# A change to a kernel

A Trainium2 kernel in raw Bass. Each change is traced through the code before it is run; then its result is given, and at the end why.

## The inputs

From the reference program:

~~~python
D_MODEL = 1024
BATCH = 1
SEQ = 512
DEPTH = 1
LRU_WIDTH = D_MODEL * 5 // 4
LRU_HEADS = 10
LRU_HEAD_DIM = LRU_WIDTH // LRU_HEADS
LRU_C = 8.0
LRU_CONV = 4
POOL_WIDTH = D_MODEL
POOL_WINDOWS = (2, 4, 8, 16)
POOL_GROUPS = len(POOL_WINDOWS)
POOL_GROUP_DIM = POOL_WIDTH // POOL_GROUPS
N_BRANCHES = 2
IN_WIDTH = LRU_WIDTH + POOL_WIDTH + N_BRANCHES * D_MODEL
D_FF = D_MODEL * 11 // 4
FFN_CONV = 3
RMS_EPS = 1e-6
SSM_WIDTH = 512
SSM_GROUP = 16
SSM_GROUPS = SSM_WIDTH // SSM_GROUP
SSM_STATE = 64
ATT_HEADS = 8
ATT_HEAD_DIM = 64
ATT_WIDTH = ATT_HEADS * ATT_HEAD_DIM
KV_LATENT = 128
IDX_HEADS = 4
IDX_HEAD_DIM = 64
TOPK_MAX = 256
Q_BLOCK = 128
FFN_HIDDEN = ((-(-8 * D_MODEL // 3) + 255) // 256) * 256
IN_SIZES = (SSM_WIDTH, ATT_WIDTH, KV_LATENT, IDX_HEADS * IDX_HEAD_DIM, IDX_HEAD_DIM, IDX_HEADS, D_MODEL, D_MODEL)
D_IN = sum(IN_SIZES)
EPS = 1e-6
_drawn_inputs = setup_inputs
def setup_inputs(seed=0):
    out = dict(first_inputs(seed))
    for name, value in second_inputs(seed + 1).items():
        if name != "x":
            out[name + "_2"] = value
    return out
def setup_inputs(seed=0):
    import zlib
    import numpy as np
    out = dict(_drawn_inputs(seed))
    spreads = {}
    factors = {'b_gate': 8.0,
     'ba_f': 8.0,
     'bx_f': 8.0,
     'ba_b': 8.0,
     'bx_b': 8.0,
     'b_pool': 8.0,
     'conv_f_b': 7.528,
     'b_mod_2': 5.779,
     'norm1_g_2': 8.0,
     'ssm_a_re_2': 64.0,
     'ssm_a_im_2': 64.0,
     'ssm_log_dt_2': 64.0,
     'ssm_b_re_2': 64.0,
     'ssm_b_im_2': 64.0,
     'ssm_c_re_2': 64.0,
     'ssm_c_im_2': 64.0,
     'b_ssm_glu_2': 46.898,
     'kv_norm_g_2': 8.0,
     'idx_k_norm_g_2': 8.0,
     'norm2_g_2': 3.892}
    for name, (base, spread) in spreads.items():
        noise = np.random.default_rng([zlib.crc32(name.encode()), seed]).standard_normal(out[name].shape)
        drawn = base * np.exp(spread * noise) if base else spread * noise
        out[name] = jnp.asarray(drawn.astype(out[name].dtype))
    for name, factor in factors.items():
        out[name] = (out[name] * factor).astype(out[name].dtype)
    return out
~~~

## The kernel

This version passes the check below. Parts that the changes do not touch are left out, as marked.

~~~python
from contextlib import ExitStack
import numpy as np
import concourse.bass as bass
from concourse import mybir
F32 = mybir.dt.float32
F32R = mybir.dt.float32r
ALU = mybir.AluOpType
ACT = mybir.ActivationFunctionType
S = 512
UB = 8
NRAW = 4
NHI = 4
# ... lines 13 to 35 left out
SMALL = [("t0", 20), ("t1", 20), ("t2", 20), ("t3", 20), ("half8", 20), ("neg8", 20), ("mag", 16),
         ("pc", 144), ("ps", 144), ("dt", 16), ("ang", 16), ("kk", 16), ("rr", 16), ("lre", 16),
         ("lim", 16), ("den", 16), ("ta", 16), ("tb", 16), ("cre", 16), ("cim", 16),
         ("mod", 48), ("gs1", 8), ("gs2", 8), ("r1", 4), ("r2", 4), ("r", 28), ("wi", 16), ("m8", 8),
         ("need", 1), ("nm", 16), ("rsm", 16), ("lami", 80), ("ckr", 64), ("cki", 64),
         ("mag4", 16), ("sh", 8)]
SOFF = {}
_o = 0
for _n, _c in SMALL:
    SOFF[_n] = _o
    _o += _c
NSML = _o
PARTS = {"p": "pool", "i": "lru_in", "l": "lru", "m": "pmix", "b": "bb", "g": "ga"}
_count = dict.fromkeys(PARTS, 0)
MIX = []
for _c in "pgigigppppmpiliilgpiilmmlipmggmmimmlblbglbilbblbblb":
    MIX.append((PARTS[_c], _count[_c]))
    _count[_c] += 1
FIRST_IN = [("w_in", 0), ("w_in", 10), ("w_in", 1), ("w_in", 11)]
FIRST_UP = [("w_up", 0), ("w_up", 22), ("w_up", 1), ("w_up", 23)]
FIRST_IN_2 = [("w_in_2", 0), ("w_in_2", 1), ("w_in_2", 2), ("w_in_2", 3)]
FIRST_FFN_2 = [("w_ffn_gate_2", 0), ("w_ffn_up_2", 0), ("w_ffn_gate_2", 1), ("w_ffn_up_2", 1)]
SOFTPLUS_AT = 0
EARLY_HEAD = 3
NMB, NMC = 5, 10
SHIFT_UNITS = [*range(133, 137), *range(181, 185)]
def mod_home(u):
    return ("mb", u % NMB) if u < 24 else ("mc", (u - 24) % NMC)
ORDER = (
    "dgsgsggssgsgdggdsgdggdgggsgsgsgsgssddgsggggsggggdgudsgggdsgdggdgugddggdguggdddugugduggugdg"
    "gdgdgddgggdsgggguddgddddggggugdguuduuudduddduuuudduuuddddduuuuauddudddudduuddddagaauaaaaaa"
# ... lines 67 to 72 stand in the diff
          ("t", 2), ("c", 2), ("b", 3), ("o", 1), ("t", 3), ("c", 3), ("o", 2), ("o", 3)]
CONSTS = {2: ("p", 0), 4: ("b", 0), 6: ("c", 0), 8: ("t", 0), 10: ("b", 1), 12: ("c", 1), 14: ("t", 1),
          16: ("b", 2), 18: ("c", 2), 20: ("t", 2), 22: ("b", 3), 23: ("c", 3), 24: ("t", 3)}
TURNS = {6: ("b", 0), 9: ("c", 0), 12: ("b", 1), 15: ("c", 1), 18: ("b", 2), 21: ("c", 2),
         23: ("b", 3), 26: ("c", 3)}
TABS = {"bt": (0, 1024), "tt": (1024, 512), "cs": (1536, 1024), "cp": (2560, 1024)}
class Book:
    def __init__(self):
        self.events, self.gone, self.home, self.before, self.real = {}, {}, {}, {}, False
    def note(self, name, event):
        if self.real:
            assert self.events[name] == event, name
        else:
            assert name not in self.events, name
            self.events[name] = event
    def free(self, name, event):
        if not self.real:
            self.gone.setdefault(name, []).append(event)
    def at(self, *name):
        return self.events[name] if self.real else self.events.get(name, (None, 0))
    def freed(self, *name):
        most = {}
        for b in self.before[name]:
            for sem, n in self.gone[b] if self.real else self.gone.get(b, ()):
                if n > most.get(id(sem), (sem, 0))[1]:
# ... lines 98 to 102 left out
    def tick(self, name=None, *freed):
        self.n += self.by
        if name:
            self.book.note(name, (self.sem, self.n))
        self.release(*freed)
        return self.sem, self.by
# ... lines 109 to 113 left out
    def now(self):
        return self.sem, self.n
class Eng:
    def __init__(self, eng):
        self.eng, self.seen = eng, {}
    def wait_ge(self, *events):
        for sem, value in events:
            if value > self.seen.get(id(sem), 0):
                self.seen[id(sem)] = value
                self.eng.wait_ge(sem, value)
class Counting:
# ... lines 125 to 128 left out
    reciprocal = memset = max = match_replace = tensor_tensor_reduce = done
class Units:
    def __init__(self, depth, made=0):
        self.blocks, self.next, self.depth = 0, made, depth
# ... lines 133 to 144 left out
class Kit:
    def __init__(self, nc, top, x_d, w_d, mod_d, cond_d, vec_d, cst_d, edge_d, ssm_d, uk_d, spill_d,
                 tab_d, xs_d, out_d):
        self.nc = nc
        self.x_d, self.w_d, self.mod_d, self.vec_d, self.cst_d, self.edge_d = (
            x_d, w_d, mod_d, vec_d, cst_d, edge_d)
# ... lines 151 to 155 left out
        self.at, self.freed = book.at, book.freed
        def sig(name, by=1):
            s = Sig(book, top.enter_context(nc.semaphore(name)), by)
            self.sigs.append(s)
            return s
        self.sigs = []
        self.pe_done, self.act_done = sig("pe_done"), sig("act_done")
        self.dve_done, self.pool_done = sig("dve_done"), sig("pool_done")
        self.w_hi, self.w_neg = sig("w_hi"), sig("w_neg")
        self.w_lo = [sig(f"w_lo{i}", 16) for i in range(NLO)]
        self.raw_in = [sig(f"raw_in{i}", 16) for i in range(NRAW)]
        self.mod_in = [sig(f"mod_in{i}", 16) for i in range(NMB + NMC)]
        self.x_out = [sig(f"x_out{i}", 16) for i in range(8)]
        self.x_in = [sig(f"x_in{i}", 16) for i in range(8)]
        self.cond_in = sig("cond_in", 16)
        self.gain_in, self.raw_part = sig("gain_in", 16), sig("raw_part", 16)
        self.vec_in, self.ident_in, self.tri_in, self.edge_in = (
            sig(n, 16) for n in ("vec_in", "ident_in", "tri_in", "edge_in"))
        self.ssm_in, self.uk_in, self.ki_in = (sig(n, 16) for n in ("ssm_in", "uk_in", "ki_in"))
        self.st_in = [sig(f"st_in{i}", 16) for i in range(4)]
        self.tab_out = {n: sig(f"{n}_out", 16) for n in TABS}
        self.tab_in = [sig(f"tab_in{q}", 16) for q in range(4)]
        self.gate_io = [sig(f"gate_io{i}", 16) for i in range(16)]
        self.y_out = [sig(f"y_out{i}", 16) for i in range(2)]
        def sb(name, shape, dt=F32):
            return top.enter_context(nc.sbuf_tensor(name, shape, dt))
        self.banks = [top.enter_context(nc.psum_tensor(f"ps{i}", [128, S], F32))[:, :]
# ... lines 183 to 191 stand in the diff
        self.whi = sb("whi", [128, NHI, UB * 128], F32R)
        self.wlo = sb("wlo", [128, NLO, UB * 128], F32R)
        self.base = (nc.sbuf_base + 31) // 32 * 32
        assert self.base % row == 0
# ... lines 196 to 201 stand in the diff
        return self.vec[:, VOFF[name] + j:VOFF[name] + j + n]
    def sm(self, name, j=0, n=1):
        if name == "lamr":
            return self.lams[:, j:j + n]
        return self.sml[:, SOFF[name] + j:SOFF[name] + j + n]
    def place(self, i, n):
        if (i, n) not in self.made:
            self.made[i, n] = [self.nc.alloc_sbuf_tensor_at(
                f"pl_{k}{i}_{n}", [128, n * S], t, offset=self.base + 4 * S * i)[:, :]
                for k, t in (("f", F32), ("r", F32R))]
        return self.made[i, n]
    def sb(self, *name):
        return self.place(*self.book.home[name])[0]
    def sr(self, *name):
        return self.place(*self.book.home[name])[1]
    def powers(self):
        return self.sb("scp")[:, 0:1280].rearrange("p (c k i n) -> p c k i n", c=2, k=5, i=4)
    def ps(self, *name):
        return self.banks[self.bank[name]]
# ... lines 221 to 226 stand in the diff
        return self.sm("r", 4 * ROOTS.index(3 if n == "g" else n) + t, cols)
def layout(k):
    home, before = k.book.home, k.book.before
    free = [(i, None) for i in range(k.slots)]
    def put(name, i, n, old):
        assert name not in home, name
        home[name] = (i, n)
        before[name] = [o for o in dict.fromkeys(old) if o is not None]
    def take(*name):
        i, old = free.pop(0)
        put(name, i, 1, [old])
    def run(names, n, top=False):
        have = dict(free)
        i = next(i for i in sorted(have, reverse=top) if all(i + j in have for j in range(n)))
        free[:] = [f for f in free if not i <= f[0] < i + n]
        if len(names) == 1:
            put(names[0], i, n, [have[i + j] for j in range(n)])
        else:
            w = n // len(names)
            for j, name in enumerate(names):
                put(name, i + w * j, w, [have[i + w * j + q] for q in range(w)])
    def give(*name):
        i, n = home[name]
        free.extend((i + j, name) for j in range(n))
    def pair(*name):
# ... lines 252 to 428 left out
    def dsa():
# ... lines 430 to 433 left out
        take("sq", "ki", 0)
        yield
        yield
        give("sq", "ki", 0)
# ... lines 438 to 443 left out
        for t in (3, 2, 1):
# ... lines 445 to 449 left out
            for rnd in (2, 5, 8, 11, 14):
                if t == 3 and rnd == 2:
                    take("ck")
                    take("sq", "ck", 0)
                if t == 3 and rnd == 5:
                    give("sq", "ck", 0)
# ... lines 456 to 460 left out
                if t == 2 and rnd == 2:
                    for i in range(4):
                        take("vt", i)
                    give("ck")
# ... lines 465 to 567 left out
def tensor_engine(k, T):
    at, sb, sr, sm, done = k.at, k.sb, k.sr, k.sm, k.pe_done
    queries = k.queries
    matmul, transpose = T.eng.matmul, T.eng.transpose
    free = [(i, None) for i in range(NBANK)]
    ready = set()
    warm = 0
# ... lines 575 to 578 left out
        k.book.before[tile] = [old] if old else []
# ... lines 580 to 583 left out
    def block(tile, kk, pair, out, start, stop):
# ... lines 585 to 596 left out
        mm = matmul(out, wh, sr(pair, kk, "lo"), start=False, stop=stop)
        if stop or j == UB - 1:
            mm.then_inc(*done.tick(tile if stop else None))
# ... lines 600 to 638 left out
    def sums(norms, m, first=0, last=7):
# ... lines 640 to 642 left out
        for i, n in enumerate(norms):
            T.wait_ge(at("sq", n, m) if m == last and n != 1 else at("sq_part", n, m))
            for t in range(4):
                c = 4 * i + t
                mm = matmul(b[:, c:c + 1], sb("sq", n, m)[:, 128 * t:128 * t + 128], k.ones[:, 0:1],
                            start=m == first and c == 0, stop=m == last and c == 4 * len(norms) - 1)
            mm.then_inc(*done.tick(None, ("sq", n, m)))
# ... lines 650 to 652 left out
    def sums_of(n, rows):
        b = take("sums", n)
        T.wait_ge(at("sq", n, 0))
        for t in range(4):
            mm = matmul(b[:, t:t + 1], sb("sq", n, 0)[0:rows, 128 * t:128 * t + 128],
                        k.ones[0:rows, 0:1], start=True, stop=True)
        mm.then_inc(*done.tick(("sums", n), ("sq", n, 0)))
        give("sums", n)
    def shift_cols(i):
        b = take("shift_cols", i)
        T.wait_ge(at("shift_sum", i))
        for n in range(4):
            mm = matmul(b[:, n:n + 1], sb("shift", i)[:, 128 * n:128 * n + 128], k.ones[:, 0:1],
                        start=n == 0, stop=n == 3)
        mm.then_inc(*done.tick(("shift_cols", i), ("shift", i)))
        give("shift_cols", i)
    def sums_once(*norms):
        b = take("sums", norms[0])
        for i, n in enumerate(norms):
            T.wait_ge(at("sq_part", n, 0))
            for t in range(4):
                mm = matmul(b[:, 4 * i + t:4 * i + t + 1], sb("sq", n, 0)[:, 128 * t:128 * t + 128],
                            k.ones[:, 0:1], start=i == t == 0, stop=(i, t) == (len(norms) - 1, 3))
            mm.then_inc(*done.tick(("sums", norms[0]) if n == norms[-1] else None, ("sq", n, 0)))
        give("sums", norms[0])
    def keep_warm(*widths):
        nonlocal warm
        warm += 1
        b = take("warm", warm)
        for w in widths:
            mm = matmul(b[:, 0:w], k.ident, k.vec[:, 0:w], start=True, stop=True)
        mm.then_inc(*done.tick(None, ("warm", warm)))
        give("warm", warm)
    def keep_warm_by_ones(n):
        nonlocal warm
        warm += 1
        b = take("warm", warm)
        for _ in range(n):
            mm = matmul(b[:, 0:128], k.ones, k.ones, start=True, stop=True)
        mm.then_inc(*done.tick(None, ("warm", warm)))
        give("warm", warm)
    def to_rows(n, copy=None):
        b = take("rows", copy or n)
        T.wait_ge(at("inv_rms2") if n == 3 else at("inv_rms", 3 if n == "g" else n))
# ... lines 697 to 704 stand in the diff
    keep_warm_by_ones(17)
    first(FIRST_IN, "v1", {(3, 1): lambda: sums([1], 0, last=4), (4, 2): lambda: sums([1], 4, last=4),
                           (5, 0): lambda: to_rows(1)})
    done.release(*[("v1", m, h) for m in range(8) for h in ("hi", "lo")])
    for kind, i in MIX:
        if kind == "ga":
            tile("w_in", 18 + i, range(8), "h1")
        elif kind == "pool":
            tile("w_in", 10 + i, range(8), "h1")
        elif kind == "lru_in":
            tile("w_in", i, range(8), "h1")
        elif kind == "lru":
            for n in ("wa_f", "wa_b", "wx_f", "wx_b"):
                tile(n, i, [i], "xp")
            done.release(("xp", i, "hi"), ("xp", i, "lo"))
        elif kind == "pmix":
            g = i // 2
            tile("w_pool", i, [2 * g, 2 * g + 1], "pooled")
            if i % 2:
                done.release(*[("pooled", q, h) for q in (i - 1, i) for h in ("hi", "lo")])
        else:
            tile("w_in", 26 + i, range(8), "h1")
            tile("p_b", i, range(8), "yb")
    done.release(*[("yb", t, h) for t in range(8) for h in ("hi", "lo")])
    for m in range(8):
# ... lines 730 to 739 left out
    def turn_b(q):
        for c in range(2):
            b = take("s5_turn", c, q)
            T.wait_ge(at("s5_b", q))
            for i in range(4):
                mm = transpose(b[:, 128 * i:128 * i + 128],
                               sb("sbp")[:, 512 * c + 128 * i:512 * c + 128 * i + 128], k.ident)
            mm.then_inc(*done.tick(("s5_turn", c, q)))
            give("s5_turn", c, q)
    def taps(q):
# ... lines 750 to 752 left out
        for c in range(2):
            for i in range(4):
                mm = matmul(b[32 * i:32 * i + 32, 0:128].rearrange("p (k n) -> p k n", n=32),
                            sb("sbp")[:, 512 * c + 128 * i + 3:512 * c + 128 * i + 128:TAPS],
                            cp[:, c, 0:TAPS, i], start=c == 0, stop=c == 1, tile_position=(0, 32 * i))
        mm.then_inc(*done.tick(("s5_taps", q)))
# ... lines 759 to 784 left out
    def s5():
        take("mags")
        for step, q in PLACES:
            if step == "b":
                for c in range(2):
                    b = take("bu", c, q)
                    T.wait_ge(at("bt", q), at("st", q))
                    for i in range(4):
                        cols = slice(128 * i, 128 * i + 128)
                        mm = matmul(b[:, cols],
                                    sb("bt", q)[:, 512 * c + 128 * i:512 * c + 128 * i + 128],
                                    sb("st", q)[:, cols], start=True, stop=True)
                    mm.then_inc(*done.tick(("bu", c, q), *([("bt", q)] if c else [])))
                    give("bu", c, q)
            elif step == "o":
# ... lines 800 to 804 left out
                               sb("tt", q)[:, 128 * i + 32 * n:128 * i + 32 * n + 32],
# ... lines 806 to 808 left out
                for c, state in ((0, "q1"), (1, "q3")):
                    T.wait_ge(at("state", c, q))
                    for n in range(TAPS):
                        for i in range(4):
                            mm = matmul(
# ... lines 814 to 818 left out
                mm.then_inc(*done.tick(("s5_y", q), ("q1", q), ("q3", q), ("tt", q), ("cp", q),
# ... lines 820 to 823 left out
    def dsa():
# ... lines 825 to 831 left out
        for t in range(4):
            mm = transpose(b[:, 128 * t:128 * t + 128], sb("kw")[:, 128 * t:128 * t + 128], k.ident)
        mm.then_inc(*done.tick(("kw_turn",)))
        give("kw_turn")
        yield
        sums_of("ki", 64)
        yield
        yield
        to_rows("ki")
        yield
        yield
        for t in (3, 2, 1):
            kmax = 128 * (t + 1)
            for hh in range(4):
                rows = slice(64 * (hh % 2), 64 * (hh % 2) + 64)
                b = take("rel_ps", t, hh)
                T.wait_ge(at("qi", hh // 2), at("ki"), at("ki_2"))
# ... lines 849 to 852 left out
            for rnd in (2, 5, 8, 11, 14):
                if t == 3 and rnd == 2:
                    tile("w_in_2", 8, range(8), "u")
                elif t == 3 and rnd == 5:
                    sums_of("ck", 128)
                    yield
                    yield
                    to_rows("ck")
                elif t == 3 and rnd == 8:
                    for i in range(4):
                        b = take("k_ps", i)
                        T.wait_ge(at("ck"), at("uk"))
                        matmul(b, k.uk[:, 0, 128 * i:128 * i + 128], sb("ck"), start=True,
                               stop=True).then_inc(*done.tick(("k_ps", i)))
                        give("k_ps", i)
                elif t == 2 and rnd == 2:
                    for q in range(4):
                        b = take("v_ps", q)
                        matmul(b, sb("ck")[:, 128 * q:128 * q + 128], k.uk[:, 1, :], start=True,
                               stop=True).then_inc(*done.tick(("v_ps", q)))
                        give("v_ps", q)
                    done.release(("ck",), ("uk",))
# ... lines 875 to 893 left out
        for hp in range(4):
            yield from scores(hp)
            for hh in (2 * hp, 2 * hp + 1):
                for q in range(4):
                    b = take("p_turn", hh, q)
                    for t in range(q, 4):
                        T.wait_ge(at("p_part", hh, t))
                        mm = transpose(b[:, 128 * t:128 * t + 128],
                                       queries("fs", hh, t=t)[:, 128 * q:128 * q + 128], k.ident)
                    mm.then_inc(*done.tick(("p_turn", hh, q)))
# ... lines 904 to 907 left out
            for q in range(4):
                for h, hh in enumerate((2 * hp, 2 * hp + 1)):
                    T.wait_ge(at("pt", hh, q), at("vt", q))
                    mm = matmul(b[64 * h:64 * h + 64, 128 * q:S],
                                sb("vt", q)[:, 64 * hh:64 * hh + 64], sb("pt", hh, q)[:, 128 * q:S],
                                start=q == 0, stop=q == 3, tile_position=(0, 64 * h))
            mm.then_inc(*done.tick(("att_ps", hp)))
# ... lines 915 to 968 left out
    def sums_others(h):
        b = take("sums", 6, h)
        T.wait_ge(at("sq_part", 6, 0))
        for i in range(2):
            t = 2 * h + i
            mm = matmul(b[:, i:i + 1], sb("sq", 6, 0)[:, 128 * t:128 * t + 128], k.ones[:, 0:1],
                        start=i == 0, stop=False)
        mm.then_inc(*done.tick(None, ("sq", 6, 0)))
    def sums_last(h):
        b = k.ps("sums", 6, h)
        T.wait_ge(at("sq", 6, 7, h))
        for i in range(2):
            t = 2 * h + i
            mm = matmul(b[:, i:i + 1], sb("sq", 6, 7)[:, 128 * t:128 * t + 128], k.ones[:, 0:1],
                        start=False, stop=i == 1)
        mm.then_inc(*done.tick(("sums", 6, h), ("sq", 6, 7)))
        give("sums", 6, h)
    def half_rows(h, copy=0):
        b = take("rows", 6, h, copy)
        T.wait_ge(at("inv_rms", 6, h))
        for i in range(2):
            mm = matmul(b[:, 128 * i:128 * i + 128],
                        k.factor(6, 2 * h + i).broadcast_to([128, 128]), k.ident, start=True, stop=True)
        mm.then_inc(*done.tick(("rows", 6, h, copy)))
        give("rows", 6, h, copy)
    def last_tile(between):
        begin = len(k.plan)
        for h in range(2):
            cols = slice(256 * h, 256 * h + 256)
            out = take("last", h)
            for kk in range(22):
# ... lines 1000 to 1006 left out
                hi, lo = sr("act2", kk, "hi")[:, cols], sr("act2", kk, "lo")[:, cols]
                matmul(out[:, 0:256], wh, hi, start=kk == 0, stop=False)
                matmul(out[:, 0:256], wl, hi, start=False, stop=False)
                mm = matmul(out[:, 0:256], wh, lo, start=False, stop=kk == 21)
                if kk == 21:
                    mm.then_inc(*done.tick(("last", h)))
# ... lines 1013 to 1023 left out
def scalar_engine(k, A):
    at, sb, sr, ps, freed, vc, sm, done = k.at, k.sb, k.sr, k.ps, k.freed, k.vc, k.sm, k.act_done
    queries = k.queries
    act = A.eng.activation
# ... lines 1028 to 1043 left out
    def square(n, m, src, made, scale=1.0, last=False):
        if last:
            A.eng.preload_act_table(ACT.Sqrt)
        A.wait_ge(at(*made), *freed("sq", n, m))
        act(sb("sq", n, m), src, ACT.Square, scale=scale).then_inc(*done.tick(("sq", n, m)))
    def root(n, width):
        A.wait_ge(at("sums", n))
        act(sm("r", 4 * ROOTS.index(n), 4), ps("sums", n)[:, 0:4], ACT.Sqrt, bias=EPS,
            scale=1.0 / width).then_inc(*done.tick(("root", n), ("sums", n)))
    def rounded(pair, m, src, made):
        A.wait_ge(at(*made), *freed(pair, m, "hi"))
        act(sr(pair, m, "hi"), src, ACT.Copy).then_inc(*done.tick((pair, m, "hi")))
    def factorless(pair, m, src, made, gain, *gained):
        A.wait_ge(at(*made), at(*gained), *freed(pair, m, "hi"))
# ... lines 1058 to 1069 left out
            act(sr(pair, m, "hi"), sb("nf", n, m), ACT.Identity if shift else ACT.Copy,
                **({"bias": shift(m)} if shift else {})).then_inc(*done.tick((pair, m, "hi")))
# ... lines 1072 to 1075 left out
    A.eng.dma_start(k.vec[:, 0:8], k.vec_d[:, 0:8]).then_inc(*k.gain_in.tick(("gain",)))
    A.eng.dma_start(k.raw[:, 0, 0:512], k.w_d[0][:, 0:512]).then_inc(*k.raw_part.tick(("raw_part",)))
    A.eng.dma_start(sb("x0", 1), k.x_d[1]).then_inc(*k.x_in[1].tick(("x0", 1)))
    A.eng.dma_start(k.raw[:, 1, :], k.w_d[1]).then_inc(*k.raw_in[1].tick(("raw", 1)))
    A.eng.preload_act_table(ACT.Sqrt)
# ... lines 1081 to 1110 left out
    A.eng.preload_act_table(ACT.Exp)
# ... lines 1112 to 1119 left out
    for kind, i in MIX:
# ... lines 1121 to 1135 left out
        elif kind == "lru":
# ... lines 1137 to 1158 left out
            A.eng.preload_act_table(ACT.Exp)
# ... lines 1160 to 1232 left out
    for m in range(8):
        weights(22)
        if m == 7:
            A.eng.preload_act_table(ACT.Sqrt)
# ... lines 1237 to 1246 left out
    act(sm("r2", 0, 4), sm("r2", 0, 4), ACT.Sqrt, bias=EPS * EPS, scale=1.0 / 1024).then_inc(
# ... lines 1248 to 1268 left out
    def proj(tile, w, scale=1.0, made=None):
        weights(8)
        A.wait_ge(at("w_in_2", w), *freed(*tile))
        act(sb(*tile), ps("w_in_2", w), ACT.Copy, scale=scale).then_inc(
            *done.tick(made or tile, ("w_in_2", w)))
    def dsa():
# ... lines 1275 to 1278 left out
        square("ki", 0, sb("kw"), ("kw",))
# ... lines 1280 to 1285 left out
        root("ki", 64)
# ... lines 1287 to 1289 left out
        A.wait_ge(at("ki"), at("wi"), at("kw_turn"))
        A.eng.dma_start(sb("kw")[64:128], sb("kw")[0:64]).then_inc(*k.ki_in.tick(("ki_2",)))
        yield
        for t in (3, 2, 1):
# ... lines 1294 to 1299 left out
            for rnd in (2, 5, 8, 11, 14):
                if t == 3 and rnd == 2:
                    proj(("ck",), 8, made=("ck_in",))
                    square("ck", 0, sb("ck"), ("ck_in",))
                elif t == 3 and rnd == 5:
                    root("ck", 128)
# ... lines 1306 to 1337 left out
    def gates():
        for g in range(16):
# ... lines 1340 to 1347 left out
            A.eng.dma_start(k.spill_d[g], sb("gate", g)).then_inc(
# ... lines 1349 to 1380 left out
    for m in range(8):
# ... lines 1382 to 1385 left out
        if m == 5:
            A.eng.preload_act_table(ACT.Sqrt)
# ... lines 1388 to 1415 left out
    A.eng.preload_act_table(ACT.Sqrt)
    for h in range(2):
        cols = slice(256 * h, 256 * h + 256)
        A.wait_ge(at("x", 6, 7, h), *freed("sq", 6, 7))
        act(sb("sq", 6, 7)[:, cols], sb("xz", 7)[:, cols], ACT.Square).then_inc(
            *done.tick(("sq", 6, 7, h)))
        A.wait_ge(at("sums", 6, h))
        act(k.factor(6, 2 * h, 2), ps("sums", 6, h)[:, 0:2], ACT.Sqrt, bias=EPS,
            scale=1.0 / 1024).then_inc(*done.tick(("root", 6, h), ("sums", 6, h)))
    A.wait_ge(at("rows", 6, 1, 1), *freed("row", 6))
    act(sb("row", 6)[:, 256:512], ps("rows", 6, 1, 1)[:, 0:256], ACT.Copy).then_inc(
        *done.tick(("row", 6)))
    for m in (0, 7):
        A.wait_ge(at("x", 7, m, 1))
        A.eng.dma_start(k.out_d[m][:, 256:512], sb("xz", m)[:, 256:512]).then_inc(
            *k.y_out[1].tick(("y", m)))
def vector_engine(k, V):
    at, sb, sr, ps, freed, vc, sm, done = k.at, k.sb, k.sr, k.ps, k.freed, k.vc, k.sm, k.dve_done
    queries = k.queries
    tt, ts, stt = V.eng.tensor_tensor, V.eng.tensor_scalar, V.eng.scalar_tensor_tensor
    scan, copy, memset = V.eng.tensor_tensor_scan, V.eng.tensor_copy, V.eng.memset
    reciprocal = V.eng.reciprocal
    def add_square(n, m, last=7):
        if 0 < m <= last:
            V.wait_ge(at("sq", n, m), at("sq", n, 0), done.now())
            tt(sb("sq", n, 0), sb("sq", n, 0), sb("sq", n, m), ALU.add).then_inc(
                *done.tick(("sq_part", n, 0) if m == last else None, ("sq", n, m)))
# ... lines 1443 to 1452 stand in the diff
            *done.tick((pair, m, "lo"), *freed_by))
    def halves(pair, m, src, *freed_by):
        V.wait_ge(done.now(), *freed(pair, m, "hi"))
        copy(sr(pair, m, "hi"), src).then_inc(*done.tick((pair, m, "hi")))
        rest(pair, m, src, *freed_by)
    def normed(n, pair, xname, made, gain, shift=None, between={}):
        def factored(m):
            V.wait_ge(at("row", n), at(*made, m), *freed("nf", n, m))
            stt(sb("nf", n, m), sb(xname, m), gain(m), sb("row", n), ALU.mult,
                ALU.mult).then_inc(*done.tick(("nf", n, m)))
        factored(0)
        for m in range(8):
            if m < 7:
                factored(m + 1)
            if shift:
                V.wait_ge(at(pair, m, "hi"), *freed(pair, m, "lo"))
                stt(sr(pair, m, "lo"), sb("nf", n, m), shift(m), sr(pair, m, "hi").bitcast(F32),
                    ALU.add, ALU.subtract).then_inc(*done.tick((pair, m, "lo"), ("nf", n, m)))
            else:
                rest(pair, m, sb("nf", n, m), ("nf", n, m))
            if m in between:
                between[m]()
    memset(k.ones, 1.0).then_inc(*done.tick(("ones",)))
    def add_squares(m, *tiles):
        for q in tiles:
            V.wait_ge(at("sq", 1, m), at("sq", 1, q), done.now())
            tt(sb("sq", 1, m), sb("sq", 1, m), sb("sq", 1, q), ALU.add).then_inc(
                *done.tick(("sq_part", 1, m) if q % 4 == 3 else None, ("sq", 1, q)))
    def gained_rest(m):
        V.wait_ge(at("x0", m), at("gain"), at("v1", m, "hi"))
        stt(sr("v1", m, "lo"), sb("x0", m), vc("g_mix", m), sr("v1", m, "hi").bitcast(F32),
            ALU.mult, ALU.subtract).then_inc(*done.tick(("v1", m, "lo")))
    def remainder(u, cols, raw, hi, lo):
        V.wait_ge(at(*raw), at(*hi))
        tt(k.wlo[:, u, cols], k.raw[:, u, cols], k.whi[:, u, cols].bitcast(F32),
           ALU.subtract).then_inc(*done.tick(lo))
    gained_rest(0)
    square(1, 0, sb("x0", 0), ("x0", 0))
    remainder(0, slice(0, 512), ("raw_part",), ("w_hi_part",), ("w_lo_part",))
    remainder(0, slice(512, 1024), ("raw", 0), ("w_hi", 0), ("w_lo", 0))
    square(1, 1, sb("x0", 1), ("x0", 1))
    gained_rest(1)
    gained_rest(2)
    square(1, 2, sb("x0", 2), ("x0", 2))
    remainder(1, slice(0, 1024), ("raw", 1), ("w_hi", 1), ("w_lo", 1))
    gained_rest(3)
    add_squares(0, 1, 2)
    square(1, 4, sb("x0", 4), ("x0", 4))
    gained_rest(4)
    add_squares(0, 3)
    remainder(2, slice(0, 1024), ("raw", 2), ("w_hi", 2), ("w_lo", 2))
    add_squares(4, 5, 6, 7)
    gained_rest(5)
    gained_rest(6)
    gained_rest(7)
    inverse(1)
    def gained_by_factor(m):
        V.wait_ge(at("rows", 1), at("x0", m), *freed("nf", 1, m))
        stt(sb("nf", 1, m), sb("x0", m), vc("g_mix", m), ps("rows", 1), ALU.mult, ALU.mult).then_inc(
            *done.tick(("nf", 1, m)))
    for m in range(8):
        gained_by_factor(m)
        if m:
            rest("h1", m - 1, sb("nf", 1, m - 1), ("nf", 1, m - 1))
    rest("h1", 7, sb("nf", 1, 7), ("nf", 1, 7))
    done.release(*[("x0", m) for m in range(8)])
    V.wait_ge(at("row", 1))
    for _, j in FIRST_IN:
        V.wait_ge(at("w_in", j))
        tt(ps("w_in", j), ps("w_in", j), sb("row", 1), ALU.mult).then_inc(
            *done.tick(("in_scaled", j), *([("rows", 1), ("row", 1)] if j == 11 else [])))
    lam = vc("lam_f", 0, 20)
    t0, t1, t2, t3 = (sm(f"t{i}", 0, 20) for i in range(4))
    V.wait_ge(at("vec"), at("tri"))
    ts(t0, lam, -1.0, None, ALU.mult).then_inc(*done.tick())
    V.wait_ge(done.now())
    tt(t0, t0, lam, ALU.min).then_inc(*done.tick(("lam_min",)))
    for b, n in (("b_gate", 16), ("ba_f", 40)):
        ts(vc(b, 0, n), vc(b, 0, n), 0.5, None, ALU.mult).then_inc(
            *done.tick(("half_bias",) if b == "ba_f" else None))
    def softplus():
# ... lines 1534 to 1536 left out
        reciprocal(t2, t2).then_inc(*done.tick())
# ... lines 1538 to 1589 left out
    def pool(t):
# ... lines 1591 to 1610 left out
        stt(prev[:, 0:S], prev[:, 0:S], 1.0 / w, f0[:, h:h + S], ALU.mult, ALU.subtract).then_inc(
# ... lines 1612 to 1635 left out
    def bc(ap, n):
        return ap.unsqueeze(2).broadcast_to([128, 16, n])
    def constants():
# ... lines 1639 to 1683 left out
        reciprocal(den, den).then_inc(*done.tick())
        for out, x1, y1, x2, y2, op in ((cre, lre, are, lim, aim, ALU.add),
                                        (cim, lim, are, lre, aim, ALU.subtract)):
# ... lines 1687 to 1695 left out
        for l in range(8):
# ... lines 1697 to 1700 left out
            tt(pc[l + 1], ta, tb, ALU.subtract).then_inc(*done.tick())
# ... lines 1702 to 1707 left out
    def powers():
# ... lines 1709 to 1717 left out
        for p, q in ((2, 1), (4, 2)):
# ... lines 1719 to 1723 left out
            tt(r[p], r[p], ta, ALU.subtract).then_inc(*done.tick())
# ... lines 1725 to 1730 left out
        tt(r[3], r[3], ta, ALU.subtract).then_inc(*done.tick())
# ... lines 1732 to 1737 left out
        for out, a, b, op in ((ckr, cre, cim, ALU.add), (cki, cim, cre, ALU.subtract)):
# ... lines 1739 to 1752 left out
        for l in range(5):
# ... lines 1754 to 1760 left out
            tt(ctab[:, :, hi], ctab[:, :, hi], tv[:, :, 0:n], ALU.subtract).then_inc(*done.tick())
# ... lines 1762 to 1765 left out
    def inputs(q):
# ... lines 1767 to 1769 left out
        bre, bim = (k.ssm_b[:, c, 4 * q:4 * q + 4, :].unsqueeze(2).broadcast_to([128, 4, TAPS, 32])
                    for c in range(2))
        cr, ci = (a[:, 4 * q:4 * q + 4, :].unsqueeze(3).broadcast_to([128, 4, TAPS, 32])
# ... lines 1773 to 1780 left out
        tt(re, re, tmp, ALU.subtract).then_inc(*done.tick())
# ... lines 1782 to 1785 left out
    def outputs(q):
        re, im = (k.powers()[:, c].rearrange("p k i n -> p i k n") for c in range(2))
        tmp = sb("sbt")[:, 0:640].rearrange("p (i k n) -> p i k n", i=4, k=5)
        cre, cim = (k.ssm_c[:, c, 4 * q:4 * q + 4, :].unsqueeze(2).broadcast_to([128, 4, 5, 32])
                    for c in range(2))
        lr, li = (a[:, 4 * q:4 * q + 4, :].unsqueeze(3).broadcast_to([128, 4, 5, 32])
# ... lines 1792 to 1803 left out
        tt(im, im, tmp, ALU.subtract).then_inc(*done.tick(("s5_c", q)))
    def turning(q):
# ... lines 1806 to 1812 left out
        for c, tab in enumerate((ctab, stab)):
            copy(tab[:, :, 0:32], sb("trig")[:, 512 * c + 128 * q:512 * c + 128 * q + 128].rearrange(
                "p (i n) -> p i n", i=4)).then_inc(*done.tick())
        for l in (5, 6):
            n = 1 << l
            lo, hi = slice(0, n), slice(n, 2 * n)
            c, i = (sm(p, 16 * (l + 2) + 4 * q, 4).unsqueeze(2).broadcast_to([128, 4, n])
# ... lines 1820 to 1826 left out
            tt(ctab[:, :, hi], ctab[:, :, hi], tv[:, :, 0:n], ALU.subtract).then_inc(*done.tick())
# ... lines 1828 to 1840 left out
    def mod_step(n=1):
        nonlocal steps
        for u in range(steps, steps + n):
# ... lines 1844 to 1847 left out
            V.eng.tensor_tensor_reduce(r, r, sb(*c), 1.0, 0.0, ALU.mult, ALU.add,
# ... lines 1849 to 1886 left out
    def factorless_rest(m, pair="v2", xname="x", made=2, gain=None):
        V.wait_ge(at("x", made, m), at(pair, m, "hi"), *freed(pair, m, "lo"))
        stt(sr(pair, m, "lo"), sb(xname, m), vc("g_ffn", m) if gain is None else gain,
            sr(pair, m, "hi").bitcast(F32), ALU.mult, ALU.subtract).then_inc(
# ... lines 1891 to 1919 left out
    def subtracted(u):
# ... lines 1921 to 1923 left out
        tt(k.wlo[:, u % NLO, :], k.raw[:, u % NRAW, :], k.whi[:, u % NHI, :].bitcast(F32),
           ALU.subtract).then_inc(*done.tick(("w_lo", u)))
# ... lines 1926 to 1952 left out
        if m == 7:
            factorless_rest(6, "v3", "xw", 3, sm("gs1", 6))
        weights(22)
        V.wait_ge(at("w_down", m), at("x_back", m))
        tt(sb("xw", m), sb("xw", m), ps("w_down", m), ALU.add).then_inc(
            *done.tick(("x", 3, m), ("w_down", m)))
        if m == 7:
            square(3, 7, sb("xw", 7), ("x", 3, 7))
            factorless_rest(7, "v3", "xw", 3, sm("gs1", 7))
            add_square(3, 7)
            add_square("g", 7)
        else:
            add_square("g", m)
            add_square(3, m)
        for q in {5: (0, 1, 2, 3), 6: (4, 5)}.get(m, ()):
            factorless_rest(q, "v3", "xw", 3, sm("gs1", q))
        if m in (5, 6):
            shift_part(0, 2 * m - 10)
            shift_part(0, 2 * m - 9)
        s5_constants(22 + m)
        if m == 2:
            done.release(("ssm_b",), ("ssm_c",), ("trig",), ("sbt",))
    r2, b = k.factor(3, 0, 4), ps("sums", 3)
    V.wait_ge(at("sums", 3))
    ts(r2, b[:, 0:4], EPS, None, ALU.mult).then_inc(*done.tick())
# ... lines 1978 to 1984 stand in the diff
        V.wait_ge(at("row", 3))
        scaled(3, ("w_in_2", j), ("in_2_scaled", j), j == 3)
    V.wait_ge(at("gain1"))
    normed(3, "u", "xw", ("x", 3), lambda m: sm("gs1", m), lambda m: sm("mod", m),
           {1: lambda: input_scaled(0), 3: lambda: input_scaled(1), 5: lambda: input_scaled(2),
            7: lambda: input_scaled(3)})
    weights(16)
    for m in range(8):
        V.wait_ge(at("rows", "g"), at("x", 3, m))
        stt(sb("xw", m), sb("xw", m), vc("g_final", m), ps("rows", "g"), ALU.mult,
            ALU.mult).then_inc(*done.tick(("x", 4, m), *([("rows", "g")] if m == 7 else [])))
    def s5():
        for step, q in PLACES:
            q1, q2, q3, q4 = (sb(f"q{i}", q) for i in (1, 2, 3, 4))
            tc, tn = sb("cs", q)[:, 0:S], sb("cs", q)[:, S:2 * S]
            if step == "t":
                re, im = ps("bu", 0, q), ps("bu", 1, q)
                V.wait_ge(at("bu", 0, q), at("cs", q), *freed("q1", q))
                tt(q1, re, tc, ALU.mult).then_inc(*done.tick())
                V.wait_ge(at("bu", 1, q), *freed("q2", q))
                tt(q2, im, tn, ALU.mult).then_inc(*done.tick(("turn_re", q)))
                V.wait_ge(*freed("q3", q))
                tt(q3, im, tc, ALU.mult).then_inc(*done.tick(None, ("bu", 1, q)))
                V.wait_ge(*freed("q4", q))
                tt(q4, re, tn, ALU.mult).then_inc(*done.tick(("turn_im", q), ("bu", 0, q)))
            elif step == "c":
                for turned, z, last in (("turned_re", q1, "scan_re"), ("turned_im", q3, "scan_im")):
                    V.wait_ge(at(turned, q), at("mags_in"))
                    for i in range(4):
                        cols = slice(128 * i, 128 * i + 128)
                        mag = ps("mags")[:, 4 * q + i:4 * q + i + 1].broadcast_to([128, 128])
                        scan(z[:, cols], mag, z[:, cols], 0.0, ALU.mult, ALU.add).then_inc(
# ... lines 2017 to 2030 left out
    def dsa():
# ... lines 2032 to 2035 left out
        inverse("ki")
        yield
        V.wait_ge(at("rows", "ki"), at("kw_turn"))
        stt(sb("kw")[0:64], sb("kw")[0:64], vc("idx_k_norm_g_2")[0:64], ps("rows", "ki")[0:64],
            ALU.mult, ALU.mult).then_inc(*done.tick(("ki",), ("rows", "ki")))
# ... lines 2041 to 2044 left out
        ts(queries("masks", t=0), k.tri, -3.3e-9, None, ALU.mult).then_inc(*done.tick(("mask", 0)))
        for t in (3, 2, 1):
# ... lines 2047 to 2058 left out
            tt(scr[:, kmax - 128:kmax], scr[:, kmax - 128:kmax], k.tri, ALU.add).then_inc(
# ... lines 2060 to 2062 left out
            for rnd in range(16):
                V.wait_ge(done.now())
                V.eng.max(m8, cur).then_inc(*done.tick())
                if rnd < 15:
                    V.wait_ge(done.now())
                    V.eng.match_replace(wk, m8, cur, -3.4e38).then_inc(*done.tick())
                    cur = wk
                if rnd in (2, 5, 8, 11, 14):
                    if t == 3 and rnd == 5:
                        yield
                        inverse("ck")
                        yield
                        V.wait_ge(at("rows", "ck"))
                        stt(sb("ck"), sb("ck"), vc("kv_norm_g_2"), ps("rows", "ck"), ALU.mult,
                            ALU.mult).then_inc(*done.tick(("ck",), ("rows", "ck")))
# ... lines 2078 to 2098 left out
        def scores(hp):
            for t in (3, 2, 1, 0):
                for h, hh in enumerate((2 * hp, 2 * hp + 1)):
# ... lines 2102 to 2104 left out
                    V.eng.tensor_tensor_reduce(
# ... lines 2106 to 2109 left out
        for hp in range(4):
# ... lines 2111 to 2113 left out
            reciprocal(r, r).then_inc(*done.tick(("p_inv", hp)))
# ... lines 2115 to 2206 left out
    for h in range(2):
        cols = slice(256 * h, 256 * h + 256)
        x7, r = sb("xz", 7)[:, cols], k.factor(6, 2 * h, 2)
        V.wait_ge(at("last", h), at("x", 5, 7))
        stt(x7, ps("last", h)[:, 0:256], sm("mod", 47), x7, ALU.mult, ALU.add).then_inc(
            *done.tick(("x", 6, 7, h), ("last", h)))
        V.wait_ge(at("root", 6, h))
        reciprocal(r, r).then_inc(*done.tick(("inv_rms", 6, h)))
        for m in range(2 * h, 8):
            V.wait_ge(at("rows", 6, h, 0), at("x", 6, 7, h) if m == 7 else at("x", 6, m))
            if m < 2:
                V.wait_ge(at("xg", m))
            x = sb("xz", m)[:, cols]
            stt(x, x, vc("final_g_2", m), ps("rows", 6, h, 0)[:, 0:256], ALU.mult,
                ALU.mult).then_inc(*done.tick(("x", 7, m, h)))
def gpsimd_engine(k, P):
    at, sb, sr, freed, done = k.at, k.sb, k.sr, k.freed, k.pool_done
    tt = P.eng.tensor_tensor
    units = Units(NLO, 2)
    def halves(due):
        for u in due:
            if u in BY_VECTOR:
                continue
            P.wait_ge(at("w_neg", u))
            P.eng.dma_start(k.wlo[:, u % NLO, :].bitcast(F32), k.raw[:, u % NRAW, :],
                            accum_op=ALU.add).then_inc(*k.w_lo[u % NLO].tick(("w_lo", u)))
    def weights(n):
        halves(units.due(n))
    def normed():
        halves(units.ahead())
        weights(32)
    P.eng.dma_start(k.ident, k.cst_d[0]).then_inc(*k.ident_in.tick(("ident",)))
    normed()
    for kind, i in MIX:
        if kind == "bb":
            weights(16)
        elif kind == "ga" or (kind in ("pool", "lru_in") and i > 1):
            weights(8)
        elif kind == "lru":
            weights(4)
        elif kind == "pmix":
            weights(2)
    weights(70 + 8 + 10 + 64)
    normed()
    weights(8 * 40)
    weights(8 * 22)
    halves(units.ahead())
    weights(32)
    def s5():
        for step, q in PLACES:
            q1, q2, q3, q4 = (sb(f"q{i}", q) for i in (1, 2, 3, 4))
            if step == "t":
                P.wait_ge(at("turn_re", q))
                tt(q1, q1, q2, ALU.add).then_inc(*done.tick(("turned_re", q)))
                P.wait_ge(at("turn_im", q))
                tt(q3, q3, q4, ALU.subtract).then_inc(*done.tick(("turned_im", q)))
            elif step == "c":
                P.wait_ge(at("back_re", q))
                tt(q1, q1, q2, ALU.subtract).then_inc(*done.tick(("state", 0, q), ("q2", q)))
                P.wait_ge(at("back_im", q))
                tt(q3, q3, q4, ALU.add).then_inc(*done.tick(("state", 1, q), ("q4", q)))
            elif step == "o":
                P.wait_ge(at("ys", q, "hi"), *freed("ys", q, "lo"))
                tt(sr("ys", q, "lo"), sb("yg", q), sr("ys", q, "hi").bitcast(F32),
                   ALU.subtract).then_inc(*done.tick(("ys", q, "lo"), ("yg", q)))
# ... lines 2272 to 2299 left out
    def glu():
        for m in range(8):
# ... lines 2302 to 2305 left out
            P.wait_ge(at("glu_out", m), at("sg", m))
# ... lines 2307 to 2319 left out
    cols = slice(256, 512)
    for m in range(2):
        P.wait_ge(at("row", 6), at("xg", m), at("sq", 6, m))
        tt(sb("xz", m)[:, cols], sb("xg", m)[:, cols], sb("row", 6)[:, cols], ALU.mult).then_inc(
            *done.tick(("x", 7, m, 1)))
def sync_engine(k, Q):
    at, sb, sr, freed = k.at, k.sb, k.sr, k.freed
    dma = Q.eng.dma_start
# ... lines 2328 to 2354 left out
    dma(k.tri, k.cst_d[1]).then_inc(*k.tri_in.tick(("tri",)))
# ... lines 2356 to 2554 left out
def build(nc, *tensors):
    with ExitStack() as top:
# ... lines 2557 to 2562 left out
        for real in (False, True):
# ... lines 2564 to 2566 left out
            def eng(e):
                return Eng(e if real else Counting())
            tensor_engine(k, eng(nc.tensor))
            scalar_engine(k, eng(nc.scalar))
            vector_engine(k, eng(nc.vector))
            gpsimd_engine(k, eng(nc.gpsimd))
            sync_engine(k, eng(nc.sync))
        return k.plan
def lay_out(inputs, plan):
    f = {k: np.asarray(v) for k, v in inputs.items()}
    one = {k: v[0] for k, v in f.items() if k not in ("x", "g_final", "final_g_2", "c_2")}
    ki = np.zeros((1024, 3584), np.float32)
    w = one["w_in_2"]
    ki[:, 0:1408] = w[:, 0:1408]
    ki[:, 1408:1476] = w[:, 1408:1476]
    ki[:, 1536:3584] = w[:, 1476:3524]
# ... lines 2583 to 2585 left out
    mats["w_in_2"] = ki
# ... lines 2587 to 2610 left out
    cst = np.zeros((2, 128, 128), np.float32)
    cst[0] = np.eye(128)
    cst[1] = np.where(np.arange(128)[None, :] <= np.arange(128)[:, None], 0.0, NEG)
    t = np.arange(S)
    edge = np.ones((128, 4, 2, 8), np.float32)
    for g, wd in enumerate((2, 4, 8, 16)):
        lo = np.clip(t - wd // 2, 0, S - 1)
        hi = np.clip(t + wd // 2 - 1, 0, S - 1)
# ... lines 2619 to 2631 left out
    cond = np.broadcast_to(f["c_2"].reshape(1, 1024), (128, 1024))
    x = f["x"][0].T.reshape(8, 128, S)
    arrays = {"x": x, "w": stream, "mod": mod, "cond": cond, "vec": vec, "cst": cst, "edge": edge, "ssm": ssm,
              "uk": uk}
    return {k: np.ascontiguousarray(a) for k, a in arrays.items()}
SHAPES = {"x": (8, 128, S), "w": (NUNIT, 128, UB * 128), "mod": (48, 128, 1024), "cond": (128, 1024),
          "vec": (128, NV), "cst": (2, 128, 128), "edge": (128, 4, 2, 8), "ssm": (128, 4, 16, 32),
# ... lines 2639 to 2655 left out
~~~

## The check

Each version is built for the chip and then run in the instruction-level simulator with its race detector on. The run must end, and the outputs must be finite and agree with the reference within bounds. A version can fail by a data race, a semaphore race, a deadlock, NaN or inf, wrong values, a read of memory that it has not written, or a refusal by the build. The simulator fills memory that was never written with NaN and refuses most reads of bytes that still belong to an earlier tile.

## Change 1, to the kernel above

~~~diff
--- before.py
+++ after.py
@@ -67,6 +67,8 @@
     "auaaaaa"
 )
 ROOTS = [1, 2, 3, "ki", "ck", 5, 6]
+ROWS = [1, 2, 3, "g", "ki", "ck", 5]
+NROWS = 3
 TAPS = 4
 NCH = S // TAPS
 PLACES = [("b", 0), ("t", 0), ("c", 0), ("b", 1), ("t", 1), ("o", 0), ("b", 2), ("c", 1),
@@ -183,9 +185,12 @@
                       for i in range(NBANK)]
         row = 4 * S
         self.vec = sb("vec", [128, NV])
-        self.cst = sb("cst", [128, 3, 128])
+        at_cst = (nc.sbuf_base + 31) // 32 * 32
+        sb("cst", [128, 3, 128])
         self.lams = sb("lams", [128, 80])
-        self.ident, self.ones, self.tri = (self.cst[:, i, :] for i in range(3))
+        self.ident, self.ones, self.tri, self.ident_r = (
+            nc.alloc_sbuf_tensor_at(n, [128, 128], t, offset=at_cst + 512 * i)[:, :]
+            for n, t, i in (("ident", F32, 0), ("ones", F32, 1), ("tri", F32, 2), ("ident_r", F32R, 0)))
         start = (nc.sbuf_base + 31) // 32 * 32
         sb("gap", [128, -start % row // 4])
         self.raw = sb("raw", [128, NRAW, UB * 128])
@@ -196,6 +201,7 @@
         self.slots = NSLOT
         sb("slots", [128, NSLOT * S])
         self.sml = sb("sml", [128, NSML])
+        self.fac = sb("fac", [128, 2, 4 * NROWS], F32R)
         self.made = {}
         self.bank = {}
     def vc(self, name, j=0, n=1):
@@ -221,6 +227,9 @@
     def queries(self, *name, t):
         i, c = ((1, 384), (2, 0), (1, 0), (0, 0))[t]
         return self.sb(*name, i)[:, c:c + 128 * (t + 1)]
+    def factor_part(self, n, h, t=0, cols=1):
+        c = 4 * (ROWS.index(n) % NROWS) + t
+        return self.fac[:, h, c:c + cols]
     def factor(self, n, t=0, cols=1):
         if n == 3:
             return self.sm("r2", t, cols)
@@ -697,8 +706,10 @@
         if n == 1:
             T.wait_ge(at("ident"))
         for t in range(4):
-            mm = matmul(b[:, 128 * t:128 * t + 128],
-                        k.factor(n, t).broadcast_to([128, 128]), k.ident, start=True, stop=True)
+            for h in range(2):
+                mm = matmul(b[:, 128 * t:128 * t + 128],
+                            k.factor_part(n, h, t).broadcast_to([128, 128]), k.ident_r,
+                            start=h == 0, stop=h == 1)
         mm.then_inc(*done.tick(("rows", copy or n)))
         give("rows", copy or n)
     T.wait_ge(at("ones"))
@@ -1443,10 +1454,17 @@
     def square(n, m, x, made):
         V.wait_ge(at(*made), *freed("sq", n, m))
         tt(sb("sq", n, m), x, x, ALU.mult).then_inc(*done.tick(("sq", n, m)))
+    def factor_parts(n, r, made):
+        hi, lo = (k.factor_part(n, h, 0, 4) for h in range(2))
+        V.wait_ge(done.now())
+        copy(hi, r).then_inc(*done.tick())
+        V.wait_ge(done.now())
+        tt(lo, r, hi.bitcast(F32), ALU.subtract).then_inc(*done.tick(made))
     def inverse(n):
         r = k.factor("g" if n == 3 else n, 0, 4)
         V.wait_ge(at("root", n))
-        reciprocal(r, r).then_inc(*done.tick(("inv_rms", n)))
+        reciprocal(r, r).then_inc(*done.tick())
+        factor_parts("g" if n == 3 else n, r, ("inv_rms", n))
     def rest(pair, m, src, *freed_by):
         V.wait_ge(at(pair, m, "hi"), *freed(pair, m, "lo"))
         tt(sr(pair, m, "lo"), src, sr(pair, m, "hi").bitcast(F32), ALU.subtract).then_inc(
@@ -1978,7 +1996,8 @@
     V.wait_ge(done.now())
     tt(r2, r2, b[:, 4:8], ALU.add).then_inc(*done.tick(("mean2",), ("sums", 3)))
     V.wait_ge(at("root2"))
-    reciprocal(r2, r2).then_inc(*done.tick(("inv_rms2",)))
+    reciprocal(r2, r2).then_inc(*done.tick())
+    factor_parts(3, r2, ("inv_rms2",))
     inverse(3)
     weights(16)
     def input_scaled(j):
~~~

### Trace

**Step 1. The diff, hunk by hunk.**
- Hunk 1: adds `ROWS` (7 norm names) and `NROWS = 3`.
- Hunk 2: `cst` stays 128 x 3 x 128 F32, but `ident`, `ones` and `tri` become tensors placed at `at_cst + 512 * i`; `ident_r` (F32R) is placed on `ident`'s bytes.
- Hunk 3: new SBUF tensor `fac`, [128, 2, 12] F32R, after `sml`.
- Hunk 4: `factor_part(n, h, t, cols)` maps a norm to a slot of four columns.
- Hunk 5: `to_rows` issues two F32R matmuls (hi, lo) per 128-column block instead of one F32 matmul.
- Hunk 6: `factor_parts` on the Vector engine; `inverse` now names `("inv_rms", n)` on the lo write.
- Hunk 7: the same for `r2`, with `("inv_rms2",)`.

**Step 2. Placement of the constants.** `at_cst` is `nc.sbuf_base` rounded up to 32, taken immediately before `sb("cst", ...)`. The unchanged code locates `raw` and the slots by the same rounding. Each constant takes 128 * 4 = 512 bytes, so `ident` is at +0, `ones` at +512 and `tri` at +1024, ending at +1536, exactly the size of `cst`. `lams` follows, so nothing else owns those bytes. The visible users name `k.ident`, `k.ones` and `k.tri`; none names `k.cst`. Whether an omitted line does cannot be seen.

**Step 3. Does `fac` fit?** It adds 2 * 12 * 4 = 96 bytes. Summing `SMALL`: 120 through `neg8`, 136 with `mag`, 424 with `pc` and `ps`, 600 through `cim`, 664 through `gs2`, 700 through `r`, 757 through `rsm`, 965 through `cki`, 989 in all. `sml` is thus 3956 bytes, 3968 when rounded to 32. With `fac` the two take 4064. `self.base` is a multiple of 2048 and the slots are 2048 each, so the space behind them is about a whole number of 2048-byte rows if the limit is about 208 KiB. With about two rows left, 4064 likely fits. `NSLOT` and `NLO` are omitted, so the full total cannot be formed; growth is small.

**Step 4. Who writes `ident_r` before it is read?** The bytes come from `P.eng.dma_start(k.ident, k.cst_d[0])`, which ticks `("ident",)`. `to_rows(1)` executes `T.wait_ge(at("ident"))` before its matmuls, and later calls are on the same engine after it. The values are 0.0 and 1.0, exact in any rounded format. Could the build object to an F32R operand whose writer was F32? The Trainium skill does not say. The kernel already writes `k.wlo[...].bitcast(F32)` by DMA and multiplies it as F32R, so an F32 DMA under an F32R operand is not foreign to it. However, `ident_r` has no writer under its own tensor name, which leaves some risk.

**Step 5. The new matmul operands.** The stationary operand is `factor_part(n, h, t)`, [128, 1] broadcast to [128, 128]; the moving operand is [128, 128]; the output is 128 fp32 columns in PSUM. Both inputs are F32R, so dtypes agree. `out[m, j] = sum_k f[k] * ident[k, j] = f[j]`, the same row as before. A zero step on the stationary side was already used by the F32 form.

**Step 6. Do the accumulation flags hold?** For t = 0: h = 0 starts and writes columns 0:128, and h = 1 adds the lo part. For t = 1: h = 0 starts and clears the bank's bits, not its data. The Trainium skill's PSUM page says a `first_mm` clears bits over the whole bank on the quadrants the matmul writes, and that another group still open there loses its partial sum. Group 0 has ended, so columns 0:128 keep hi + lo. The last trip, t = 3, writes 384:512 likewise. Matmuls complete in program order, so the one `mm.then_inc` on the last matmul covers all eight.

**Step 7. `factor_parts` on the Vector engine.** `reciprocal(r, r)` ticks; `V.wait_ge(done.now())` waits for that exact count; `copy(hi, r)` ticks; a second `done.now()` wait precedes `tt(lo, r, hi.bitcast(F32), ALU.subtract)`, which ticks `made`. Both same-engine read-after-write pairs have a semaphore wait, which the Trainium skill's VectorE page requires because DRAIN does not make them safe. The copy and the subtraction match `halves` and `rest` in form. hi + lo restores r to far below the check's likely bounds.

**Step 8. Names.** `inverse(1)` gives `("inv_rms", 1)`, awaited by `to_rows(1)`. For 3, `factor_parts(3, r2, ("inv_rms2",))` fills slot 2 and `to_rows(3)` waits on `inv_rms2`. `inverse(3)` uses `factor("g")`, fills the parts of "g" and ticks `("inv_rms", 3)`; `to_rows("g")` waits for `at("inv_rms", 3)`. "ki" and "ck" go through `inverse` in the printed lines. The calls for 2 and 5 are omitted. Norm 6 uses `half_rows`, still with `k.factor` and F32 `k.ident`, so its absence from `ROWS` is harmless.

**Step 9. Slot reuse.** Indices modulo 3: 1 to 0, 2 to 1, 3 to 2, "g" to 0, "ki" to 1, "ck" to 2, 5 to 0. The highest column is 4 * 2 + 3 = 11, inside 12. `factor_parts` takes no `freed` wait, so can it overwrite parts the Tensor engine still reads?
- "g" over 1: the Vector engine already waited for `at("rows", 1)` in `gained_by_factor`, ticked by the last reading matmul.
- "ck" over 3: it waited for `at("row", 3)` in `input_scaled`, made from those rows.
- 5 over "g": it waited for `at("rows", "g")` in the loop over m before the later phase.
- "ki" over 2: the consumer of row 2 is omitted, but `normed`'s `V.wait_ge(at("row", n))` shows the pattern, and a whole feed-forward phase lies between.

A `copy` call of `to_rows` would be a second reader; no printed line makes one.

**Step 10. Event counts.** Each `inverse` now makes three ticks instead of one. `Sig.tick` counts them in both the dry and real passes, and `Book.note` is called once per name. Waits use recorded events, so no fixed number goes stale. No wait was removed, and the new waits are only on the Vector engine's own earlier work, so no cycle arises.

**Step 11. Weighing.** No printed line yields a race, a stale read or a wrong sum. The riskiest new access is the unguarded overwrite of a `fac` slot, closed for slot 0 by `V.wait_ge(at("rows", 1), ...)` and `V.wait_ge(at("rows", "g"), ...)`. Next come the build's view of `ident_r` and the tight space after the slots. The forecast is that the version passes, with a build refusal as the main alternative.

Verdict before the run: it passes the check (chance of passing: 77 in 100).

### Result

The version read memory that it had not written, or went out of bounds.

~~~text
RuntimeError: Attempt to read data for sbuf tensor ident_r_52 (id: 12) accessed memory that's potentially conflicting with
  - ident_49 (line 192, 
~~~

## Trying a fix

Step 4 found this as its remaining risk: the refused read is of `ident_r_52`, while `ident_49` at the same offset is what the DMA wrote. The message is cut after line 192. One tensor must own those bytes, with the other dtype reached by `bitcast`, as for `k.wlo`.

~~~diff
--- before.py
+++ after.py
@@ -189,7 +189,8 @@
         sb("cst", [128, 3, 128])
         self.lams = sb("lams", [128, 80])
-        self.ident, self.ones, self.tri, self.ident_r = (
+        self.ones, self.tri, self.ident_r = (
             nc.alloc_sbuf_tensor_at(n, [128, 128], t, offset=at_cst + 512 * i)[:, :]
-            for n, t, i in (("ident", F32, 0), ("ones", F32, 1), ("tri", F32, 2), ("ident_r", F32R, 0)))
+            for n, t, i in (("ones", F32, 1), ("tri", F32, 2), ("ident_r", F32R, 0)))
+        self.ident = self.ident_r.bitcast(F32)
         start = (nc.sbuf_base + 31) // 32 * 32
         sb("gap", [128, -start % row // 4])
~~~

The DMA into `k.ident` now writes the tensor `ident_r` through an F32 view, and both the F32 transposes and the F32R matmuls read that same tensor, so no second owner remains. No byte moves and no count changes. The remaining risks are a `fac` slot overwritten behind a left-out reader and some left-out use of `k.ident` that a bitcast view does not suit. The `k.wlo` precedent weighs for a pass. Chance of passing: 86 in 100.

The patched version was refused by the build.

~~~text
DOES NOT COMPILE: [INTERNAL_ERROR] [NCC_INLA001] Unhandled exception with message: === BIR verification failed ===
Reason: Instruction output is consumed by FP32r matmult I-382 but is not rounded to FP32r
Instruction: I-12803
Opcode: DMACopy
Instruction Source: (DMACopy: I-12803)Source Kernel "kernel:"File "kernel.py",line 2258
Output index: 0
Argument AP:
Access Pattern: [[128,128],[1,128]]
Offset: 0
Memory Location: {ident_r_51}@SB<0,18464>(128x512)#Internal DebugInfo: <ident_r_51||[128, 128]>
[cut]
~~~

### A second try, on top of the first

The run no longer shows the ownership fault: the build now refuses the version and names one tensor, `ident_r_51`, at 18464. The fault behind it lies in the writer. The message says that a DMACopy, I-12803, line 2258, feeds FP32r matmul I-382 without rounding; its access pattern covers 128 by 128, which is the load of `k.cst_d[0]`. The new F32R reads of `k.ident_r` in `to_rows` set it off, and the `k.wlo` precedent was a wrong guide, since those DMAs accumulate. A repair can supply a rounding engine write. The accepted form is `copy(hi, r)` on Vector. The gap before `raw` is 160 bytes, so 512 more there would move the slots; `k.tri`'s bytes, filled later, can stage the load if the `tri` DMA waits for the copy.

~~~diff
--- before.py
+++ after.py
@@ -1493,4 +1493,6 @@
                 between[m]()
     memset(k.ones, 1.0).then_inc(*done.tick(("ones",)))
+    V.wait_ge(at("ident_raw"))
+    copy(k.ident_r, k.tri).then_inc(*done.tick(("ident",)))
     def add_squares(m, *tiles):
         for q in tiles:
@@ -2256,5 +2258,5 @@
         halves(units.ahead())
         weights(32)
-    P.eng.dma_start(k.ident, k.cst_d[0]).then_inc(*k.ident_in.tick(("ident",)))
+    P.eng.dma_start(k.tri, k.cst_d[0]).then_inc(*k.ident_in.tick(("ident_raw",)))
     normed()
     for kind, i in MIX:
@@ -2373,4 +2375,5 @@
     load_x(7)
     dma(k.vec[:, 8:NV], k.vec_d[:, 8:NV]).then_inc(*k.vec_in.tick(("vec",)))
+    Q.wait_ge(at("ident"))
     dma(k.tri, k.cst_d[1]).then_inc(*k.tri_in.tick(("tri",)))
     for u in units.ahead():
~~~

The only writer of `ident_r` is now a Vector copy with F32R output. `to_rows(1)` waits for it under the name `ident`, and the `tri` DMA waits for it before it overwrites the staging bytes. The copy follows only the memset and a DMA that waits for nothing, so no cycle arises, and no space is added. The remaining risk is a left-out early use of `k.ident`, or a further rule of the build on the `fac` operands that this refusal hid. Chance of passing: 83 in 100.

The patched version passed the check.

The pass confirms the two repairs together: one owner for the bytes, and a rounding writer. The patched version was not run on a chip. The second try says that the run no longer shows the ownership fault, but the build refused that version before any simulation, so only the last run speaks to that fault. In the second try, "since those DMAs accumulate" is a guess: no run shows why the build accepts the DMAs into `k.wlo`. Staging in `k.tri` adds an order: the `tri` DMA and all that Sync issues after it now wait for the Vector copy, and the copy, with all that Vector does after it, waits for the load of the identity.

## Why change 1 failed

Two rules decide the case. The first comes from the check's text and the first run's message: bytes belong to the tensor that last wrote them, so a semaphore wait such as `T.wait_ge(at("ident"))` orders the read but does not transfer ownership. The second comes from the build's message: an instruction whose output an FP32r matmul consumes must round that output to FP32r, and the plain DMA copy from `k.cst_d` through an F32 view does not; the DMAs into `k.wlo` the build accepts all the same. That the values are 0.0 and 1.0, exact in either format, does not help, because the verifier judges the writer and not the data.

Before the change `ident` was a slice of the F32 tensor `cst`, written and read under that one tensor and used in F32 matmuls and transposes, so neither rule was broken.

A chip has no tensor names. By the code the DMA lands the same 0.0 and 1.0 at the address read, behind a semaphore wait, so the printed lines show no ordering fault. The objections on record are the simulator's and the build's.

The trace in hindsight. Step 4 is where the trace went wrong, twice. It left the missing writer as "some risk", comforted by `k.wlo[...].bitcast(F32)`. A bitcast stays within tensor `wlo`, whereas `alloc_sbuf_tensor_at` makes a second tensor. The kernel does have F32 and F32R twins at one offset, in `place`, yet the printed uses write `sr(...)` and read the same name, as in `sr(pair, m, "hi").bitcast(F32)`. That habit pointed to the failure beforehand.

The same step asked whether the build could object to an F32R operand with an F32 writer, and the first try showed that it does. The values being exact and the likeness to `wlo` were no answer. The change itself rounds its other operand on an engine, in `copy(hi, r)`; the identity had no such write.

Step 2 is also false in saying that nothing else owns the bytes: it counts `ident`, `ones` and `tri`, and leaves out `ident_r`, a second tensor on the 512 bytes of `ident`. The reservation by `sb("cst", [128, 3, 128])` does no harm, since the patched version keeps it and passes. Step 11 ranks the overwrite of a `fac` slot above the view of `ident_r`, but it was the read in `to_rows(1)` that failed, and it failed in the simulator.

Step 9 closed "ki" over norm 2 on a pattern and on distance; the consumer of those rows is not printed. The patched version passed with that reuse in place. The sums of step 3 (989 columns, 3956 bytes, 4064 with `fac`) recount correctly.

To carry over. When a change reads existing bytes as another dtype, check two things: that the read uses the tensor that last wrote them, which a bitcast keeps and a second allocation at the same offset does not, and that the build accepts the writer of an F32R matmul operand as one that rounds. A Vector copy with an F32R output was accepted here, and a plain DMA copy was refused even for exact values.
